# A change to a kernel

A Trainium2 kernel in Tile. Each change is traced through the code before it is run; then its result is given, and at the end why.

## The inputs

From the reference program:

~~~python
D_MODEL = 1024
BATCH = 1
SEQ = 256
DEPTH = 2
GRID_W = 64
CTX_LEN = 256
N_MIXERS = 2
S5_H = 16
S5_G = D_MODEL // S5_H
S5_P = 64
DT_MIN, DT_MAX = 1e-3, 1e-1
POOL_WINDOWS = (2, 4, 8, 16)
POOL_G = len(POOL_WINDOWS)
POOL_DG = D_MODEL // POOL_G
N_EXPERTS = 16
N_EXPERT_GROUPS = 4
EXPERTS_PER_GROUP = N_EXPERTS // N_EXPERT_GROUPS
TOP_K = 2
D_FF = 1024
N_S5_LAYERS = (DEPTH + 1) // 2
N_POOL_LAYERS = DEPTH // 2
DN_ALPHA = (2 * DEPTH) ** 0.25
DN_BETA = (8 * DEPTH) ** -0.25
LN_EPS = 1e-5
kernel_name = 'hybrid_s5_pool_moe_dit'
_drawn_inputs = setup_inputs
def setup_inputs(seed: int = 0) -> dict:
    key = jax.random.key(seed)
    ks = jax.random.split(key, 26)
    f32 = jnp.float32
    def nrm(k, shape, s):
        return jax.random.normal(k, shape, f32) * s
    D, G, P, H, E, F = D_MODEL, S5_G, S5_P, S5_H, N_EXPERTS, D_FF
    n_idx = jnp.arange(P, dtype=f32)
    return {
        'x': nrm(ks[0], (BATCH, SEQ, D), 1.0),
        'c': nrm(ks[1], (BATCH, D), 1.0),
        'ctx': nrm(ks[2], (BATCH, CTX_LEN, D), 1.0),
        'c_ctx': nrm(ks[3], (D,), 1.0),
        'mod_w': nrm(ks[4], (DEPTH, D, 6 * D), 0.5 * D ** -0.5),
        'mod_b': nrm(ks[5], (DEPTH, 6 * D), 0.02),
        'ln_g': 1.0 + nrm(ks[6], (DEPTH, 2, D), 0.02),
        'ln_b': nrm(ks[7], (DEPTH, 2, D), 0.02),
        's5_lam_re': -0.5 + nrm(ks[8], (N_S5_LAYERS, 2, G, P), 0.01),
        's5_lam_im': math.pi * n_idx + nrm(ks[9], (N_S5_LAYERS, 2, G, P), 0.01),
        's5_log_dt': jax.random.uniform(ks[10], (N_S5_LAYERS, 2, G), f32, math.log(DT_MIN), math.log(DT_MAX)),
        's5_b_re': nrm(ks[11], (N_S5_LAYERS, 2, G, P, H), (2 * H) ** -0.5),
        's5_b_im': nrm(ks[12], (N_S5_LAYERS, 2, G, P, H), (2 * H) ** -0.5),
        's5_c_re': nrm(ks[13], (N_S5_LAYERS, 2, G, H, P), P ** -0.5),
        's5_c_im': nrm(ks[14], (N_S5_LAYERS, 2, G, H, P), P ** -0.5),
        's5_d': nrm(ks[15], (N_S5_LAYERS, D), 1.0),
        's5_w_val': nrm(ks[16], (N_S5_LAYERS, D, D), DN_BETA * D ** -0.5),
        's5_w_gate': nrm(ks[17], (N_S5_LAYERS, D, D), D ** -0.5),
        'pool_w': nrm(ks[18], (N_POOL_LAYERS, POOL_G, POOL_DG, POOL_DG), DN_BETA * POOL_DG ** -0.5),
        'pool_scale': 1.0 + nrm(ks[19], (N_POOL_LAYERS, D), 0.02),
        'router_w': nrm(ks[20], (D, E), D ** -0.5),
        'router_b': nrm(ks[21], (E,), 0.01),
        'moe_w_gate': nrm(ks[22], (DEPTH, E, D, F), D ** -0.5),
        'moe_w_up': nrm(ks[23], (DEPTH, E, D, F), D ** -0.5),
        'moe_w_down': nrm(ks[24], (DEPTH, E, F, D), DN_BETA * F ** -0.5),
    }
def setup_inputs(seed=0):
    import zlib
    import numpy as np
    out = dict(_drawn_inputs(seed))
    spreads = {}
    factors = {'ctx': 64.0,
     'c_ctx': 64.0,
     'mod_b': 3.007,
     's5_lam_re': 64.0,
     's5_lam_im': 49.224,
     's5_log_dt': 64.0,
     's5_b_re': 64.0,
     's5_b_im': 64.0,
     's5_c_re': 64.0,
     's5_c_im': 64.0,
     's5_w_gate': 3.102,
     'pool_scale': 78.056,
     'router_b': 7.971}
    for name, (base, spread) in spreads.items():
        noise = np.random.default_rng([zlib.crc32(name.encode()), seed]).standard_normal(out[name].shape)
        drawn = base * np.exp(spread * noise) if base else spread * noise
        out[name] = __import__('jax').numpy.asarray(drawn.astype(out[name].dtype))
    for name, factor in factors.items():
        out[name] = (out[name] * factor).astype(out[name].dtype)
    return out
~~~

## The kernel

This version passes the check below. Parts that the changes do not touch are left out, as marked.

~~~python
import math
from contextlib import ExitStack, nullcontext
import numpy as np
import concourse.bass as bass
import concourse.tile as tile
from concourse import mybir
F32 = mybir.dt.float32
I32 = mybir.dt.int32
AF = mybir.ActivationFunctionType
OP = mybir.AluOpType
AX = mybir.AxisListType
PSUM = bass.MemoryType.PSUM
NE = 16
ALPHA = 4.0 ** 0.25
EPS = 1e-5
LAYER = 12 * NE
WINDOWS = (2, 4, 8, 16)
MOD_BUFS = 6
PLAN = ("z1 S5 W0 m W1 m t0 W2 m z0 t1 m l6 S6 t2 m l7 S7 W3 m x0 m r0 r1 r2 r3 g0 "
        "m r4 r5 r6 r7 g1 t3 m u0 x1 m r8 r9 m r10 r11 g2 r12 r13 m r14 r15 g3 u1")
SLOTS = 19
G1, A2, B2, G2, LG0, LB0, LG1, LB1 = range(8)
A1, B1 = 16, 17
CONST = (("ident", 128), ("tri", 128), ("ones", 128), ("iota", 64), ("jlt", 16),
         ("rowmask", 32), ("rowscale", 1), ("fold", 4),
         ("pickl", 131), ("pickc", 131), ("eye16", 16))
COFF = {}
# ... lines 28 to 31 left out
CW, CK = _o, COFF["pickl"][0]
def constants():
    p = np.arange(128)
    c = {}
    c["ident"] = np.eye(128)
    c["tri"] = p[:, None] < p[None, :]
    c["ones"] = np.ones((128, 128))
    c["iota"] = np.broadcast_to(np.arange(64), (128, 64))
    c["jlt"] = np.broadcast_to((np.arange(4)[None, :] < np.arange(4)[:, None]).reshape(16), (128, 16))
    h = p % 16
# ... lines 42 to 46 left out
    c["rowscale"] = np.where(np.isin(p % 32, [LG0, LB0, LG1, LB1, 8 + LG0, 8 + LB0]), ALPHA, 1.0).astype(np.float32)
    rows = [[A2, B2], [A1, B1], [8 + A2, 8 + B2]]
    c["fold"] = np.stack([np.isin(p % 32, t) for t in rows] + [p % 32 != 8 + G1], 1)
    out = np.concatenate([np.asarray(c[n], np.float32).reshape(128, w) for n, w in CONST], 1)
    return np.ascontiguousarray(out)
def pool_matrices():
    def box(n, k):
        t = np.arange(n)
        lo = np.clip(t - k // 2, 0, n)
        hi = np.clip(t + k - k // 2, 0, n)
        m = (t[None, :] >= lo[:, None]) & (t[None, :] < hi[:, None])
        return m / (hi - lo)[:, None]
# ... lines 59 to 65 left out
def layouts(a):
    o = {}
    A = lambda n: np.asarray(a[n])
    x, ctx = A("x")[0], A("ctx")[0]
    xr = x.reshape(32, 8, 64, 16)
    xu = np.concatenate([t[:, ::-1].transpose(1, 3, 2, 0) for t in (ctx.reshape(32, 8, 64, 16), xr)], 3).reshape(128, 8, 512)
    o["xr"] = x.reshape(32, 8, 1024).transpose(1, 0, 2).reshape(2, 128, 1024).transpose(1, 0, 2)
    o["cc"] = np.stack([A("c")[0].reshape(8, 128).T, A("c_ctx").reshape(8, 128).T], 1)
    par = lambda v: v.reshape(2, 2, 16, 2, 64).transpose(3, 4, 1, 0, 2).reshape(128, 64)
    ld = np.broadcast_to(A("s5_log_dt")[0][:, :, None], (2, 64, 64))
    o["lam"] = np.stack([par(A("s5_lam_re")[0]), par(A("s5_lam_im")[0]), par(ld)], 1)
    mat = lambda names, order: np.stack([A(n)[0].reshape(order[0]).transpose(order[1]) for n in names], 1)
    bb = mat(("s5_b_re", "s5_b_im"), ((2, 8, 4, 2, 64, 16), (3, 4, 1, 0, 2, 5))).reshape(2, 2, 64, 8, 128)
    cm = mat(("s5_c_re", "s5_c_im"), ((2, 8, 4, 2, 16, 64), (3, 5, 1, 0, 2, 4))).reshape(2, 2, 64, 8, 128)
    fl = lambda m: m.transpose(0, 2, 3, 1, 4).reshape(128, 8, 256)
    o["pk"] = np.concatenate([xu, fl(bb), fl(cm)], 2).transpose(1, 0, 2)
    o["dq"] = A("s5_d")[0].reshape(8, 128).T
    mw, mb = A("mod_w"), A("mod_b")
    mws, mbs = [], []
    for i in range(2):
        w = mw[i].reshape(8, 128, 6, 1024)
        b = mb[i].reshape(6, 1024)
        if i == 0:
            w, b = w.copy(), b.copy()
            w[:, :, :2] = w[:, :, :2].reshape(8, 128, 2, 64, 16).transpose(0, 1, 2, 4, 3).reshape(8, 128, 2, 1024)
            b[:2] = b[:2].reshape(2, 64, 16).transpose(0, 2, 1).reshape(2, 1024)
        mws.append(w.reshape(8, 128, 3, 2, 4, 256).transpose(2, 0, 1, 4, 3, 5).reshape(3, 8, 128, 2048))
        mbs.append(b.reshape(3, 2, 4, 256).transpose(0, 2, 1, 3).reshape(3, 4, 512))
    o["mw"] = np.stack(mws)
    o["mb"] = np.stack(mbs).reshape(24, 512)
    g, b = A("ln_g"), A("ln_b")
    v = np.zeros((4, 32, 256), np.float32)
    for i in range(2):
        for r, t in ((LG0, g[i, 0]), (LB0, b[i, 0]), (LG1, g[i, 1]), (LB1, b[i, 1])):
            v[:, 8 * i + r] = t.reshape(4, 256)
    for r, t in ((A2, g[0, 0]), (B2, b[0, 0]), (A1, g[0, 1]), (B1, b[0, 1]), (8 + A2, g[1, 0]), (8 + B2, b[1, 0]), (8 + G1, A("pool_scale")[0])):
        v[:, r] = t.reshape(4, 256)
    o["vec"] = v.reshape(128, 256)
    glu = lambda w: w.reshape(2, 8, 4, 16, 4, 256).transpose(4, 1, 3, 0, 2, 5).reshape(4, 128, 2048)
    o["glu"] = np.stack([glu(A("s5_w_gate")[0]), glu(A("s5_w_val")[0])])
    o["pw"] = A("pool_w")[0].reshape(8, 128, 256).transpose(1, 0, 2).reshape(128, 2, 1024)
    o["rw"] = A("router_w").reshape(8, 128, 16).transpose(1, 0, 2)
    o["rb"] = np.broadcast_to(A("router_b"), (128, 16))
    o["wg"], o["wu"], o["wd"] = A("moe_w_gate"), A("moe_w_up"), A("moe_w_down")
    o["cst"] = constants()
    o["qm"] = pool_matrices()
    return {k: np.ascontiguousarray(v) for k, v in o.items()}
class Kernel:
    def __init__(s, tc, d, out):
        s.tc, s.nc, s.d, s.out = tc, tc.nc, d, out
    def pool(s, name, bufs=1, **kw):
        return s.stack.enter_context(s.tc.tile_pool(name=name, bufs=bufs, **kw))
    def t2(s, name):
        return s.work.tile([128, 512], F32, tag="t2", name=name, bufs=13)
    def slab(s, name):
        s.nslab += 1
        return s.big.tile([128, 2, 1024], F32, tag=f"big{s.nslab % SLOTS}", name=name)
    def bank(s, tag="m"):
        return s.ps.tile([128, 512], F32, tag=tag, name="ps_" + tag, bufs=2 if tag == "m" else 1)
    def run(s):
        nc, tc = s.nc, s.tc
        with ExitStack() as s.stack:
            s.keep = s.pool("keep")
            s.ps = s.pool("ps", space=PSUM)
            s.small()
            with ExitStack() as st:
                s.mixer_s5(st)
            s.accp = s.pool("accp", space=PSUM)
            s.work = s.pool("work", reuse_waits="tile")
            s.big = s.pool("big", reuse_waits="tile")
            s.nslab = s.nload = 0
            s.W = []
# ... lines 138 to 143 left out
    def small(s):
        nc = s.nc
        s.cst = s.keep.tile([128, CK], F32, name="cst")
        s.C = {n: s.cst[:, a:b] for n, (a, b) in COFF.items() if b <= CK}
        s.vec = [s.keep.tile([128, 256], F32, name=f"vec{i}") for i in range(2)]
        s.cond = [s.keep.tile([128, 8, 32], F32, name=f"cond{i}") for i in range(2)]
        s.shift = s.keep.tile([128, 256], F32, name="shift")
        s.rw = s.keep.tile([128, 8, 16], F32, name="rw")
        s.rb = s.keep.tile([128, 16], F32, name="rb")
    def mod_setup(s):
        nc = s.nc
        for i, t in enumerate(s.cond):
            nc.scalar.activation(t[:, :, 0:16], s.cc[:, 0, :, None].to_broadcast([128, 8, 16]), AF.Silu)
            nc.scalar.activation(t[:, :, 16:32], s.cc[:, 1 - i, :, None].to_broadcast([128, 8, 16]), AF.Silu)
    def mod_step(s, i, p, k):
        nc = s.nc
        w = s.mod_tiles(s.d["mw"][i, p, k])
        def go(ps):
            for q in range(4):
                c = 4 * (3 * i + p) + q
                if k == 0:
                    nc.tensor.matmul(ps[32 * q:32 * q + 32], s.C["ident"][0:24, c:c + 1].to_broadcast([24, 32]), s.mb, start=True, stop=False, skip_group_check=True)
                last = nc.tensor.matmul(ps[32 * q:32 * q + 32], s.cond[i][:, k, :], w[q], start=False, stop=k == 7, skip_group_check=True)
            return last
        return go
    def mod_halves(s, src):
        w = []
        for h in range(2):
            t = s.mp.tile([128, 1024], F32, tag="mw", name="mw", bufs=MOD_BUFS)
            s.fetch(t, src[:, 1024 * h:1024 * h + 1024])
            w += [t[:, 0:512], t[:, 512:1024]]
        return w
    def mod_big(s, src):
        t = s.slab("mod").rearrange("p a b -> p (a b)")
        s.nc.sync.dma_start(t, src)
        return [t[:, 512 * q:512 * q + 512] for q in range(4)]
# ... lines 180 to 195 left out
    def fetch(s, dst, src):
        with s.behind(s.fetched):
            s.fetched = s.nc.sync.dma_start(dst, src)
    def behind(s, ins):
        return nullcontext() if ins is None else s.tc.issue_after(ins.ins)
    def mod_go(s, pe=None, act=None, n=1):
        for _ in range(n):
            try:
                s.mods.send((pe, act))
            except StopIteration:
                return
        return s.mod_last
    def mod_start(s):
        nc = s.nc
        nc.scalar.dma_start(s.vec[0], s.d["vec"])
        nc.scalar.dma_start(s.rw, s.d["rw"])
        nc.scalar.dma_start(s.rb, s.d["rb"])
        nc.gpsimd.tensor_scalar(s.vec[0], s.vec[0], s.C["rowscale"], None, op0=OP.mult)
        nc.gpsimd.tensor_copy(s.vec[1], s.vec[0])
    def mod_fold(s, i, p, ps, act):
        A, P = s.nc.scalar, s.nc.gpsimd
        vec, m, t = s.vec[i], [ps[:, 0:256], ps[:, 256:512]], s.mod_vec()
        with s.behind(act):
            def put(row, v):
                A.activation(t[:, 0], v, AF.Copy, scale=s.C["rowmask"][:, row:row + 1])
                return t[:, 0], OP.add
            def fold(v, j, bias=1.0):
                A.activation(t[:, 1], v, AF.Identity, scale=j, bias=bias)
                return t[:, 1], OP.mult
# ... lines 225 to 233 left out
    def spread(s, row, n, tag="m", ps=None):
        ps = s.bank(tag) if ps is None else ps
        for q in range(2):
            r = 32 * (2 * n + q) + row
            s.nc.tensor.matmul(ps[:, q * 256:(q + 1) * 256], s.C["ident"][:, r:r + 1].to_broadcast([128, 128]), s.vec[row >= 8], start=True, stop=True)
        return ps
    def columns(s, rows, name):
        n = len(rows)
        ps = s.bank("m")
        idt = s.C["ident"].rearrange("p (q r) -> p q r", r=32)
        for half in range(2):
            s.nc.tensor.matmul(ps[:, half * 4 * n:(half + 1) * 4 * n], s.vec[rows[0] >= 8][:, half * 128:(half + 1) * 128], idt[:, :, rows[0]:rows[0] + n], start=True, stop=True)
        t = s.work.tile([128, n, 8], F32, tag=name, name=name)
        s.nc.vector.tensor_copy(t.rearrange("p v (q h) -> p h q v", h=2), ps[:, 0:8 * n].rearrange("p (h q v) -> p h q v", h=2, q=4))
        return t
    def exp(s, T, out, x):
        v = s.nc.vector
        xc, t, r, q = T("e0"), T("e1"), T("e2"), T("e3")
        ti = s.tp.tile([128, 64], I32, tag="ei", name="ei")
# ... lines 253 to 270 left out
        rest, src = 2 * math.pi, x
# ... lines 272 to 278 left out
        def horner(o, cf):
            v.tensor_scalar(o, z, cf[0], None, op0=OP.mult)
            for c in cf[1:]:
                v.scalar_tensor_tensor(o, o, c, z, op0=OP.add, op1=OP.mult)
# ... lines 283 to 290 left out
    def mixer_s5(s, st):
        nc, tc, C = s.nc, s.tc, s.C
        v, P = nc.vector, nc.gpsimd
        p1, pe, pf, s.mp, pu = [st.enter_context(tc.tile_pool(name="s5" + n, bufs=1)) for n in "aefmu"]
        lam = p1.tile([128, 3, 64], F32, name="lam")
        s.fetched = nc.sync.dma_start(lam, s.d["lam"])
        s.cc = p1.tile([128, 2, 8], F32, name="cc")
        nc.scalar.dma_start(s.cc, s.d["cc"])
        S = p1.tile([128, 64, 2, 2, 2, 16], F32, name="S")
        dq = p1.tile([128, 8], F32, name="dq")
        coef = p1.tile([128, 5, 2, 2, 2, 32], F32, name="coef")
        dd = p1.tile([128, 8, 16], F32, name="dd")
        pw = pe.tile([128, 3, 9, 64], F32, name="pw")
        bz = pe.tile([128, 6, 2, 2, 4, 2, 16], F32, name="bz")
        nc.gpsimd.memset(bz, 0.0)
        sel = pe.tile([128, 2, 2, 64], F32, name="sel")
        U = pu.tile([128, 64, 64], F32, name="U")
        s.mod_setup()
        s.mod_tiles = s.mod_halves
        s.mod_vec = lambda: s.mp.tile([128, 2, 256], F32, tag="mv", name="mv")
        pr = ExitStack()
        pc = pr.enter_context(tc.tile_pool(name="s5r", bufs=1, side="right"))
        G = pc.tile([128, 3, 9, 64], F32, name="G")
        px = pr.enter_context(tc.tile_pool(name="s5x", space=PSUM, bufs=2))
        pd = st.enter_context(tc.tile_pool(name="s5d", bufs=1, space=bass.MemoryType.DRAM))
        st2 = ExitStack()
        p0 = st2.enter_context(tc.tile_pool(name="s5t", bufs=1, side="right"))
        s.tp = p0
        s.mb = p1.tile([24, 512], F32, name="mb")
        nc.scalar.dma_start(s.mb, s.d["mb"])
        nc.scalar.dma_start(s.cst, s.d["cst"][:, 0:CK])
        cst = pe.tile([128, CW - CK], F32, name="cst5")
        nc.scalar.dma_start(cst, s.d["cst"][:, CK:])
        C.update({n: cst[:, a - CK:b - CK] for n, (a, b) in COFF.items() if a >= CK})
        def part(ch):
            s.fetch(U[:, 8 * ch:8 * ch + 8].rearrange("p g c -> p (g c)"), s.d["pk"][ch][:, 0:512])
            t = pc.tile([128, 256], F32, tag="pb", name="pb", bufs=3)
            s.fetch(t, s.d["pk"][ch][:, 512:768])
            return t
        def second(ch):
            t = pe.tile([128, 256], F32, tag="pl", name="pl", bufs=5)
            s.fetch(t, s.d["pk"][ch][:, 768:1024])
            return t
# ... lines 334 to 342 left out
        T = lambda n: p0.tile([128, 64], F32, tag="t_" + n, name="t_" + n)
# ... lines 344 to 355 left out
        def big(tag, w):
            t = p0.tile([128, 9 * 64], F32, tag=tag, name=tag)
            return t[:, 0:w * 64].rearrange("p (a b) -> p a b", b=64)
        def cmul(orr, oi, a, b, w):
            x1, x2 = big("c0", w), big("c1", w)
            v.tensor_tensor(x1, a[0], b[0], OP.mult)
            v.tensor_tensor(x2, a[1], b[1], OP.mult)
            y1, y2 = big("c2", w), big("c3", w)
            v.tensor_tensor(y1, a[0], b[1], OP.mult)
            v.tensor_tensor(y2, a[1], b[0], OP.mult)
            v.tensor_tensor(orr, x1, x2, OP.subtract)
            v.tensor_tensor(oi, y1, y2, OP.add)
# ... lines 368 to 372 left out
        den, nr, fr, fi, t2 = T("den"), T("nr"), T("fr"), T("fi"), T("t2")
# ... lines 374 to 391 left out
        p2 = pr.enter_context(tc.tile_pool(name="s5b", bufs=1, side="right", reuse_waits="tile"))
        def factor(i, r, im):
            r, im = [x.rearrange("p (f c) -> p f c", f=2) for x in (r, im)]
            P.tensor_copy(coef[:, i, :, 0], r[:, :, None].to_broadcast([128, 2, 2, 32]))
            P.tensor_copy(coef[:, i, :, 1, 0], im)
            P.tensor_scalar(coef[:, i, :, 1, 1], im, -1.0, None, op0=OP.mult)
# ... lines 398 to 411 left out
        sh = [128, 4, 9, 16]
        sh2 = [128, 4, 8, 16]
        def cols(ch, d):
            c = 32 * (ch // 4) + 16 * d + 4 * (ch % 4)
            return slice(c, c + 4)
        def modulated(ch):
            uc = U[:, 8 * ch:8 * ch + 8, 0:32]
            v.tensor_tensor(uc, uc, sel[:, 0, 1, 8 * ch:8 * ch + 8, None].to_broadcast([128, 8, 32]), OP.mult)
            v.tensor_tensor(uc, uc, sel[:, 0, 0, 8 * ch:8 * ch + 8, None].to_broadcast([128, 8, 32]), OP.add)
            for g in range(8 * ch, 8 * ch + 8):
                nc.scalar.activation(U[:, g, 32:64], U[:, g, 32:64], AF.Identity, bias=sel[:, 1, 0, g:g + 1], scale=sel[:, 1, 1, g:g + 1])
        def states(hf):
            Sf = S.rearrange("p t f r d g -> p t f (r d g)")[:, :, hf]
            for i in range(5):
# ... lines 426 to 429 left out
                for a in range(0, n, 4):
                    m = min(n, 4)
                    tr = p1.tile([128, 4, 2, 64], F32, tag="tr", name="tr", bufs=2)[:, 0:m]
# ... lines 433 to 440 left out
            for t in range(31, 62):
                pq = p1.tile([128, 2, 2, 32], F32, tag=f"pq{hf}", name="pq")
# ... lines 443 to 449 left out
        def fill(ch):
            if ch > 4:
                next(scans[0])
        def added(ch, pk):
            hf, g0 = ch // 4, 4 * (ch % 4)
            bb = pk.rearrange("p (r d g h) -> p r d g h", r=2, d=2, g=4)
            x2 = pc.tile([128, 2, 2, 4, 16], F32, tag="xb", name="xb", bufs=2)
            v.tensor_tensor(x2[:, 0], bb[:, 0], bb[:, 1], OP.add)
            v.tensor_tensor(x2[:, 1], bb[:, 1], bb[:, 0], OP.subtract)
            for d in range(2):
                col = cols(ch, d)
                def gs(r):
                    a = G[:, r, :, col] if d == 0 else G[:, r, ::-1, col]
                    return a.rearrange("p s g -> p g s")[:, :, :, None].to_broadcast(sh)
                wide = lambda t: t[:, :, None, :].to_broadcast(sh)
                k1 = p2.tile(sh, F32, tag="k1", name="k1", bufs=2)
                w1 = p2.tile([128, 2] + sh[1:], F32, tag="w1", name="w1", bufs=2)
# ... lines 467 to 479 left out
                sp = px.tile([128, 512], F32, tag="sp", name="sp")
                for r in range(2):
                    tp = px.tile([128, 512], F32, tag="tp", name="tp") if r else s.bank("m")
                    for g in range(4):
                        nc.tensor.transpose(tp[:, g * 128:(g + 1) * 128], w1[:, r, g, 1 - d:9 - d].rearrange("p s h -> p (s h)"), C["ident"])
                    wt = p2.tile([128, 512], F32, tag="w1t", name="w1t", bufs=4)
# ... lines 486 to 501 left out
        def factors(ch, pk):
            cm = pk.rearrange("p (r d g h) -> p r d g h", r=2, d=2, g=4)
            x2 = pe.tile([128, 2, 2, 4, 16], F32, tag="xc", name="xc")
            P.tensor_tensor(x2[:, 0], cm[:, 0], cm[:, 1], OP.subtract)
            P.tensor_tensor(x2[:, 1], cm[:, 0], cm[:, 1], OP.add)
            if ch == 0:
                w = s.keep.tile([128, 2, 2] + sh2[1:], F32, tag="xh", name="w2_0")
            else:
                w = (pf if ch < 4 else pu if ch < 6 else p3).tile([128, 2, 2] + sh2[1:], F32, name=f"w2_{ch}")
            w2.append(w)
            for d in range(2):
                e = P
                col = cols(ch, d)
                def as_(r):
                    a = pw[:, r, 0:8, col] if d == 0 else pw[:, r, 7::-1, col]
                    return a.rearrange("p s g -> p g s")[:, :, :, None].to_broadcast(sh2)
                wide = lambda t: t[:, :, None, :].to_broadcast(sh2)
                k1 = pe.tile(sh2, F32, tag="q1", name="q1")
# ... lines 520 to 524 left out
        def lags(ch):
# ... lines 526 to 534 left out
                nc.tensor.matmul(kp[32 * g:32 * g + 32, 112:128], C["ident"][:, 32 * g:32 * g + 32], dd[:, ch], start=False, stop=True, skip_group_check=True)
            ka = pe.tile([128, 240], F32, tag="ka", name="ka", bufs=2)
            kas.append((nc.scalar.copy(ka, kp[:, 0:240]), ka))
            return last
        def spill(ch, act=None):
            dst = kd[ch // 2][ch % 2]
            if act is None:
                s.fetch(dst, kas[ch][1])
            else:
                with s.behind(act):
                    nc.scalar.dma_start(dst, kas[ch][1])
        def windows(qt):
            t = p3.tile([128, 16, 128], F32, tag="tz", name="tz", bufs=2)
            for i in range(8):
                s.fetch(t[16 * i:16 * i + 16], kd[qt][:, :, 16 * i:16 * i + 128].rearrange("c (g h) x -> h (c g) x", h=16))
            tz.append(t)
        def within(qt):
            for g in range(16):
                q, mq = g % 4, 4 * qt + g // 4
                last = nc.tensor.matmul(y[qt][32 * q:32 * q + 32, (mq % 4) * 128:(mq % 4 + 1) * 128], U[:, 16 * qt + g, 32:64], tz[qt][:, g], start=mq % 4 == 0, stop=False, skip_group_check=True)
            return last
        tz, kas = [], []
        kd = [pd.tile([2, 128, 240], F32, name=f"kd{qt}") for qt in range(4)]
        modulated(0)
        for ch in range(8):
# ... lines 560 to 572 left out
            if ch < 5:
                if ch == 0:
                    a8 = [pw[:, 0, 8], pw[:, 1, 8]]
                else:
                    sq = p1.tile([128, 8, 64], F32, tag="tr", name="sq", bufs=2)
# ... lines 578 to 585 left out
        yp = st.enter_context(tc.tile_pool(name="s5y", bufs=1, space=PSUM))
        y = [yp.tile([128, 512], F32, name=f"y{i}") for i in range(4)]
        p3 = st.enter_context(tc.tile_pool(name="s5c", bufs=1, side="right", reuse_waits="tile"))
        X = [S.rearrange("p t f r d g -> p (t f r d g)")[:, 0:2048].rearrange("p (m k) -> p m k", k=32), U[:, :, 0:32]]
        def cleared(d):
            for g2 in range(2):
                rows = slice(64 * g2, 64 * g2 + 64)
                x = X[d][rows, 32 - 32 * g2:64 - 32 * g2].rearrange("p m (a b) -> p m a b", a=2)
                act = nc.scalar.copy(x, bz[rows, 0, 0, 0, 0, 1 - g2][:, None, None].to_broadcast([64, 32, 2, 16]))
            return act
        def collected(hf, d, t0, t1, e):
            for g2 in range(2):
                rows = slice(64 * g2, 64 * g2 + 64)
                x = X[d][rows, 32 * g2:32 * g2 + 32].rearrange("p c (r g) -> p c r g", r=2)
                x = (x[:, ::-1] if d else x)[:, t0:t1]
                ins = (nc.scalar.copy if e else v.tensor_copy)(x, S[rows, 31 + t0:31 + t1, hf, :, d])
            return ins
        def readout(mq):
            for d in range(2):
                for r in range(2):
                    for h in range(2):
                        gp = 2 * mq + h
                        k = 16 * r + gp % 16
                        last = nc.tensor.matmul(y[mq // 4][64 * h:64 * h + 64, (mq % 4) * 128:(mq % 4 + 1) * 128], X[d][:, :, k],
                                                w2[gp // 4][:, d, r, gp % 4].rearrange("p s h -> p (s h)"), start=False, stop=d == 1 and r == 1, skip_group_check=True)
            return last
        def gelu(b):
            return nc.scalar.activation(yg[:, :, 4 * b:4 * b + 4].rearrange("p j m h -> p m j h"), y[b].rearrange("p (m j h) -> p m j h", m=4, j=8), AF.Gelu_apprx_tanh)
        def turned(hf):
            for q in range(4):
                rows = slice(32 * q, 32 * q + 32)
                p = s.bank("m")[:, 0:256]
                for j in range(8):
                    nc.tensor.transpose(p[:, 32 * j:32 * j + 32], yg[rows, j, 8 * hf:8 * hf + 8].rearrange("p m h -> p (m h)"), C["ident"][rows, 32 * q:32 * q + 32])
                (nc.scalar.copy if q % 2 else v.tensor_copy)(s.yT[:, 4 * hf + q], p)
# ... lines 621 to 627 left out
        yg = p3.tile([128, 8, 16, 16], F32, tag="tz", name="yg", bufs=2)
        s.yT = s.keep.tile([128, 8, 256], F32, tag="xh", name="yT")
# ... lines 630 to 649 left out
    def glu(s):
# ... lines 651 to 658 left out
        for tb in range(2):
# ... lines 660 to 668 left out
        for tb in range(2):
# ... lines 670 to 685 left out
        with s.behind(act):
            nc.scalar.activation(s.work.tile([1, 1], F32, tag="rs0", name="rs")[0:1], s.C["ones"][0:1, 0:1], AF.Sqrt)
# ... lines 688 to 690 left out
    def gauge(s, tb, after=None):
        nc, work, v = s.nc, s.work, s.nc.vector
        st = work.tile([128, 2, 6], F32, tag=f"st{tb}", name="st")
        mv = work.tile([128, 2], F32, tag=f"mv{tb}", name="mv")
        rs = work.tile([128, 1], F32, tag=f"rs{tb}", name="rs")
# ... lines 696 to 703 left out
    def norm(s):
        nc, work, v = s.nc, s.work, s.nc.vector
        s.xh = s.keep.tile([128, 2, 1024], F32, tag="xh", name="xh")
        nm = work.tile([128, 1], F32, tag="nm", name="nm")
        m, rs = s.gauge(0)
        v.scalar_tensor_tensor(nm, m, -1.0, rs, op0=OP.mult, op1=OP.mult)
        for n in range(2):
            cols = slice(n * 512, (n + 1) * 512)
            nc.scalar.activation(s.xh[:, 0, cols], s.part(0, n), AF.Identity, bias=nm, scale=rs)
        m, rs = s.gauge(1)
        for n in range(2):
            cols = slice(n * 512, (n + 1) * 512)
            v.tensor_scalar(s.xh[:, 1, cols], s.part(1, n), m, rs, op0=OP.subtract, op1=OP.mult)
    def scales(s, row):
        return [s.spread(row, n, t) for n, t in enumerate("gu")]
    def quarters(s):
        s.acc = [[s.accp.tile([128, 512], F32, tag=f"acc{tb}{n}", name="acc") for n in range(2)] for tb in range(2)]
        s.part = lambda tb, n: s.acc[tb][n]
    def accumulate(s, row):
        s.quarters()
        for tb in range(2):
            for q in range(4):
                r = 32 * q + row
                s.nc.tensor.matmul(s.acc[tb][q // 2][:, (q % 2) * 256:(q % 2 + 1) * 256], s.C["ident"][:, r:r + 1].to_broadcast([128, 128]), s.vec[row >= 8], start=q % 2 == 0, stop=False, skip_group_check=True)
    def residual(s, row):
        for n in range(2):
            a = s.spread(row, n)
            for tb in range(2):
                x = s.t2("x")
                s.nc.vector.tensor_tensor(x, s.xh[:, tb, n * 512:(n + 1) * 512], a, OP.mult)
                s.nc.tensor.matmul(s.acc[tb][n], s.C["ident"], x, start=False, stop=False, skip_group_check=True)
    def finish_prepare(s):
        t = s.slab("fab")
        s.fab = [t[:, i, n * 512:(n + 1) * 512] for i in range(2) for n in range(2)]
        for i, row in enumerate((LG1, LB1)):
            for n, ps in enumerate(s.scales(8 + row)):
                s.nc.scalar.copy(s.fab[2 * i + n], ps)
    def finish(s):
        nc, v, P = s.nc, s.nc.vector, s.nc.gpsimd
        a, b = s.fab[:2], s.fab[2:]
        o = s.out.rearrange("(c b j) d -> b j c d", b=2, j=4)
        out = s.keep.tile([128, 2, 1024], F32, tag="xh", name="out")
        cols = [slice(n * 512, (n + 1) * 512) for n in range(2)]
        g0 = s.gauge(0)
        nm = s.work.tile([128, 1], F32, tag="nm", name="nm")
# ... lines 749 to 760 left out
        for tb, n in ((0, 0), (1, 0), (0, 1), (1, 1)):
# ... lines 762 to 794 left out
        for tb in range(2):
# ... lines 796 to 801 left out
    def load(s, upto):
        while s.nload < min(upto, 2 * LAYER + 2):
            n = s.nload
            s.nload += 1
            t = s.slab(f"w{n}")
            s.W.append(t)
            if n == LAYER:
                src = s.d["qm"]
            elif n == LAYER + 1:
                src = s.d["pw"]
            else:
                i, n = (0, n) if n < LAYER else (1, n - LAYER - 2)
                e, k, q = n // 12, n // 4 % 3, n % 4
                src = s.d[("wg", "wu", "wd")[k]][i, e, 256 * q:256 * q + 256].rearrange("(k p) n -> p k n", p=128)
            if s.nload == 2 * LAYER + 2:
                s.nc.sync.dma_start(t[:, 0], src[:, 0])
                t, src = t[:, 1], src[:, 1]
            s.loaded = s.nc.sync.dma_start(t, src)
    def prepare(s, i):
        nc, work = s.nc, s.work
        v = nc.vector
        ab = s.columns([8 * i + A2, 8 * i + B2], f"ab{i}")
        s.AB[i] = ab
        s.rwa = work.tile([128, 9, 16], F32, tag="rwa", name="rwa")
        v.memset(s.rwa[:, 8], 0.0)
        v.tensor_tensor(s.rwa[:, 0:8], s.rw, ab[:, 0, :, None].to_broadcast([128, 8, 16]), OP.mult)
        ps = s.bank("m")
        for k in range(8):
            nc.tensor.matmul(ps[:, 0:16], ab[:, 1, k:k + 1].to_broadcast([128, 128]), s.rw[:, k, :], start=k == 0, stop=k == 7)
        s.rba = work.tile([128, 16], F32, tag="rba", name="rba")
        v.tensor_tensor(s.rba, ps[:, 0:16], s.rb, OP.add)
    def gains(s, i):
        nc, work = s.nc, s.work
        ps = s.bank("m")
        for q in range(4):
            r = 32 * q + 8 * i + G2
            nc.tensor.matmul(ps[64 * (q // 2):64 * (q // 2) + 64, (q % 2) * 256:(q % 2 + 1) * 256], s.C["ident"][:, r:r + 1].to_broadcast([128, 64]), s.vec[i], start=True, stop=True, skip_group_check=True)
        s.gain = work.tile([128, 512], F32, tag="gain", name="gain")
        nc.scalar.copy(s.gain, ps)
        ps = s.bank("m")
        for q in range(4):
            r = 32 * q + 8 * i + G2
            nc.tensor.matmul(ps[32 * q:32 * q + 32, 0:256], s.C["ident"][:, r:r + 1].to_broadcast([128, 32]), s.vec[i], start=True, stop=True, skip_group_check=True)
        s.gain4 = work.tile([128, 256], F32, tag="gain4", name="gain4")
        nc.scalar.copy(s.gain4, ps[:, 0:256])
    def route(s, shift):
        nc, work, C = s.nc, s.work, s.C
        hT = []
        for k in range(8):
            if k % 2 == 0:
                p = s.bank("mmgu"[k // 2])
            for tb in range(2):
                last = nc.tensor.transpose(p[:, (k % 2) * 256 + tb * 128:][:, :128], s.xh[:, tb, k * 128:(k + 1) * 128], C["ident"])
            if k % 2 == 1:
                t = s.t2("hT")
                (nc.vector.tensor_copy if k % 4 == 1 else nc.scalar.copy)(t, p)
                hT.append(t.rearrange("p (k t) -> p k t", k=2))
        lq = s.bank("m")[:, 0:256]
        s.mod_go(last, None, 2)
        for k in range(8):
            q = 32 * (k % 4)
            nc.tensor.matmul(lq[q:q + 32], s.rwa[:, k:k + 2].rearrange("p a b -> p (a b)"), hT[k // 2][:, k % 2], start=k < 4, stop=k >= 4, skip_group_check=True)
        lt = s.t2("lt")[:, 0:256]
        nc.vector.tensor_copy(lt, lq)
        lp = s.bank("m")
        for tb in range(2):
            last = nc.tensor.matmul(lp[:, tb * 16:tb * 16 + 16], lt[:, tb * 128:(tb + 1) * 128], C["rowmask"][:, 0:16], start=True, stop=True)
        with s.behind(last):
            s.accumulate(shift)
        s.mod_go(last, None, 4)
        T = lambda n, shape: work.tile([128] + shape, F32, tag="r_" + n, name="r_" + n)
        v = nc.vector
        l = T("l", [2, 16])
        v.tensor_tensor(l, lp[:, 0:32].rearrange("p (a b) -> p a b", a=2), s.rba[:, None, :].to_broadcast([128, 2, 16]), OP.add)
        mx = T("mx", [2])
        v.tensor_reduce(mx, l, axis=AX.X, op=OP.max)
        v.tensor_tensor(l, l, mx[:, :, None].to_broadcast([128, 2, 16]), OP.subtract)
        ex = T("ex", [2, 16])
        nc.scalar.activation(ex, l, AF.Exp)
# ... lines 881 to 885 left out
        def rank(x, n, nm):
            a = x[:, :, None, :].to_broadcast([128, n, 4, 4])
            b = x[:, :, :, None].to_broadcast([128, n, 4, 4])
            t = work.tile([128, 256], F32, tag="aTb", name="rank")[:, 0:32 * n]
            gt, eq = [t[:, 16 * n * j:16 * n * j + 16 * n].rearrange("p (a i j) -> p a i j", i=4, j=4) for j in range(2)]
            v.tensor_tensor(gt, a, b, OP.is_gt)
            v.tensor_tensor(eq, a, b, OP.is_equal)
            v.tensor_tensor(eq, eq, C["jlt"].rearrange("p (i j) -> p i j", i=4)[:, None].to_broadcast([128, n, 4, 4]), OP.mult)
            v.tensor_tensor(gt, gt, eq, OP.add)
            c = T("c" + nm, [n, 4])
            v.tensor_reduce(c, gt, axis=AX.X, op=OP.add)
            return c
# ... lines 898 to 908 left out
        M = T("M", [8, 4])
        v.tensor_tensor(M, m, bb, OP.mult)
        M2 = M.rearrange("p (a g) b -> p a (g b)", a=2)
        rp = s.bank("m")
        nc.tensor.matmul(rp[:, 0:16], C["tri"], M2[:, 0], start=True, stop=True)
        nc.tensor.matmul(rp[:, 16:32], C["ones"], M2[:, 0], start=True, stop=False)
        nc.tensor.matmul(rp[:, 16:32], C["tri"], M2[:, 1], start=False, stop=True)
        nc.tensor.matmul(rp[:, 32:48], C["ones"], M2[:, 0], start=True, stop=False)
        nc.tensor.matmul(rp[:, 32:48], C["ones"], M2[:, 1], start=False, stop=True)
        s.rm = T("rm", [2, 16])
        v.scalar_tensor_tensor(s.rm.rearrange("p a b -> p (a b)"), rp[:, 0:32], 1.0, M.rearrange("p a b -> p (a b)"), op0=OP.add, op1=OP.mult)
        v.tensor_scalar(s.rm, s.rm, 1.0, None, op0=OP.subtract)
        s.cnt = work.tile([1, 16], I32, tag="cnt", name="cnt")
        v.tensor_copy(s.cnt, rp[0:1, 32:48])
        v.tensor_tensor(ws, ws, bb, OP.mult)
        den = T("den", [2])
# ... lines 925 to 928 left out
    def dispatch(s, p):
        nc, work, C, v = s.nc, s.work, s.C, s.nc.vector
        sh = [128, 2, 2, 64]
        P = work.tile(sh, F32, tag="P", name="P", bufs=2)
        PW = work.tile(sh, F32, tag="PW", name="PW", bufs=2)
        pick = lambda t: t[:, :, 2 * p:2 * p + 2, None].to_broadcast(sh)
        v.tensor_tensor(P, C["iota"][:, None, None, :].to_broadcast(sh), pick(s.rm), OP.is_equal)
        v.tensor_tensor(PW, P, pick(s.Wt), OP.mult)
        XT = []
        for h in range(2):
            xp = s.bank("m").rearrange("p (k t) -> p k t", k=4)
            for k in range(4):
                for tb in range(2):
                    nc.tensor.matmul(xp[:, k], s.xh[:, tb, (4 * h + k) * 128:(4 * h + k + 1) * 128], P[:, tb].rearrange("p e t -> p (e t)"), start=tb == 0, stop=tb == 1)
            t = s.t2("XT").rearrange("p (k t) -> p k t", k=4)
            col = lambda r: s.ab[:, r, 4 * h:4 * h + 4, None].to_broadcast([128, 4, 128])
            v.tensor_tensor(t, xp, col(0), OP.mult)
            v.tensor_tensor(t, t, col(1), OP.add)
            XT.append(t)
        return XT, PW
    def back(s, PW):
        nc = s.nc
        pp = s.bank("m")
        for tb in range(2):
            nc.tensor.transpose(pp[:, tb * 128:(tb + 1) * 128], PW[:, tb].rearrange("p e t -> p (e t)"), s.C["ident"])
        PT = s.work.tile([128, 256], F32, tag="PT", name="PT", bufs=2)
        nc.scalar.copy(PT, pp[:, 0:256])
        return PT
    def product(s, X, w, tag, m):
        g = s.bank(tag)
        c = 8 * m
        for k in range(8):
            for n in range(128 // m):
                s.nc.tensor.matmul(g[m * n:m * n + m, 0:c], X(k), w[k // 2][:, k % 2, n * c:(n + 1) * c], start=k == 0, stop=k == 7)
        return g[:, 0:c]
    def gated(s, X, w, m):
        g = s.product(X, w[0], "g", m)
        sg = s.t2("sg")[:, 0:8 * m]
        s.nc.scalar.activation(sg, g, AF.Silu)
        u = s.product(X, w[1], "u", m)
        a = s.t2("a")[:, 0:8 * m]
        s.nc.vector.tensor_tensor(a, sg, u, OP.mult)
        return a
    def parts(s, t, m):
        n = m // 16
        return lambda k: t[:, (k % n) * 128 + (k // n) * m:(k % n) * 128 + (k // n) * m + m]
    def turn(s, a, m, t=None):
        nc = s.nc
        n = m // 16
        p = s.bank("m")
        for j in range(n):
            nc.tensor.transpose(p[:, j * 128:(j + 1) * 128], a[:, j * 128:(j + 1) * 128], s.C["ident"])
        t = s.t2("aT")[:, 0:8 * m] if t is None else t
        nc.scalar.copy(t, p[:, 0:8 * m])
        return s.parts(t, m)
    def scatter(s, PT, ys, stop):
        for tb in range(2):
            for n in range(2):
                s.nc.tensor.matmul(s.acc[tb][n], PT[:, tb * 128:(tb + 1) * 128], ys[n], start=False, stop=stop, skip_group_check=True)
    def more(s, e, w, base):
        nc, work, C, v = s.nc, s.work, s.C, s.nc.vector
        rm = work.tile([128, 2, 1], F32, tag="rmb", name="rmb")
        v.tensor_scalar(rm, s.rm[:, :, e:e + 1], base, None, op0=OP.subtract)
        sh = [128, 2, 32]
        P = work.tile(sh, F32, tag="Pb", name="Pb")
        PW = work.tile(sh, F32, tag="PWb", name="PWb")
        v.tensor_tensor(P, C["iota"][:, None, 0:32].to_broadcast(sh), rm.to_broadcast(sh), OP.is_equal)
        v.tensor_tensor(PW, P, s.Wt[:, :, e:e + 1].to_broadcast(sh), OP.mult)
        xp = s.bank("m")[:, 0:256].rearrange("p (k t) -> p k t", k=8)
        for k in range(8):
            for tb in range(2):
                nc.tensor.matmul(xp[:, k], s.xh[:, tb, k * 128:(k + 1) * 128], P[:, tb], start=tb == 0, stop=tb == 1)
        XT = s.t2("XTb")[:, 0:256].rearrange("p (k t) -> p k t", k=8)
        v.tensor_tensor(XT, xp, s.ab[:, 0, :, None].to_broadcast([128, 8, 32]), OP.mult)
        v.tensor_tensor(XT, XT, s.ab[:, 1, :, None].to_broadcast([128, 8, 32]), OP.add)
        pp = s.bank("m")
        for tb in range(2):
            nc.tensor.transpose(pp[0:32, tb * 128:(tb + 1) * 128], PW[:, tb], C["ident"])
        nc.scalar.copy(s.PTb, pp[0:32, 0:256])
        return s.gated(lambda k: XT[:, k], w, 32)
    def put(s, X, w):
        y = s.product(X, w, "m", 32)
        ys = [s.t2("ysb")[0:32] for n in range(2)]
        for q in range(4):
            rows = slice(32 * q, 32 * q + 32)
            s.nc.vector.tensor_tensor(ys[q // 2][:, (q % 2) * 256:(q % 2 + 1) * 256], y[rows], s.gain4[rows], OP.mult)
        s.scatter(s.PTb, ys, False)
    def overflow(s, e, w):
        tc, nc = s.tc, s.nc
        with s.behind(s.loaded):
            cnt = nc.values_load(s.cnt[0:1, e:e + 1], min_val=0, max_val=256)
        s.PTb = s.work.tile([32, 256], F32, tag="PTb", name="PTb")
        s.aTb = s.work.tile([128, 256], F32, tag="aTb", name="aTb")
        with tc.If(cnt > 64):
            with tc.If(cnt > 96):
                nc.vector.memset(s.base, 96.0)
                with tc.For_i(0, (cnt - 65) // 32, 1):
                    s.put(s.turn(s.more(e, w, s.base), 32), w[2])
                    nc.vector.tensor_scalar(s.base, s.base, 32.0, None, op0=OP.add)
            s.turn(s.more(e, w, 64.0), 32, s.aTb)
        return cnt
    def rest(s, cnt, w):
        with s.tc.If(cnt > 64):
            s.put(s.parts(s.aTb, 32), w[2])
    def moe(s, i):
        if i == 0:
            s.prepare(i)
        s.ab = s.AB[i]
        s.norm()
        s.route(8 * i + LB0)
        s.base = s.work.tile([128, 1], F32, tag="base", name="base")
        nxt = s.dispatch(0)
        s.gains(i)
        pend = None
        for p in range(NE // 2):
            XT, PW = nxt
            ys = [s.t2("ys") for n in range(2)]
            for h in range(2):
                e = 2 * p + h
                n = i * (LAYER + 2) + 12 * e
                s.load(n + SLOTS)
                w = [s.W[n + 4 * k:n + 4 * k + 4] for k in range(3)]
                if h == 0 and pend:
                    s.scatter(*pend, False)
                cnt = s.overflow(e, w)
                a = s.gated(lambda k: XT[k // 4][:, k % 4, 64 * h:64 * h + 64], w, 64)
                if e == 5:
                    s.residual(8 * i + LG0)
                if e == 7 and i == 0:
                    s.prepare(1)
                    s.pc = s.columns([A1], "pc")
                if h == 1 and p < NE // 2 - 1:
                    nxt = s.dispatch(p + 1)
                t = s.turn(a, 64)
                if h == 0:
                    PT = s.back(PW)
                if i and e == NE - 2:
                    s.finish_prepare()
                y = s.product(t, w[2], "m", 64)
                for m in range(2):
                    s.nc.vector.tensor_tensor(ys[m][64 * h:64 * h + 64], y[64 * m:64 * m + 64], s.gain[64 * m:64 * m + 64], OP.mult)
                s.rest(cnt, w)
            pend = (PT, ys)
        s.scatter(*pend, True)
        if i == 0:
            s.load(LAYER + SLOTS)
def kernel(**inputs):
    import concourse.bacc as bacc
    from concourse.bass_utils import run_bass_kernel_spmd
    nc = bacc.Bacc("TRN2", target_bir_lowering=False, num_devices=1)
    arr = layouts(inputs)
    d = {k: nc.dram_tensor("in_" + k, v.shape, F32, kind="ExternalInput").ap() for k, v in arr.items()}
    out = nc.dram_tensor("out0", (256, 1024), F32, kind="ExternalOutput").ap()
    with tile.TileContext(nc) as tc:
        Kernel(tc, d, out).run()
    r = run_bass_kernel_spmd(nc, [{"in_" + k: v for k, v in arr.items()}], core_ids=[0])
    return r.results[0]["out0"].reshape(1, 256, 1024)
~~~

## The check

Each version is built for the chip and then run in the instruction-level simulator with its race detector on. The run must end, and the outputs must be finite and agree with the reference within bounds. A version can fail by a data race, a semaphore race, a deadlock, NaN or inf, wrong values, a read of memory that it has not written, or a refusal by the build. The simulator fills memory that was never written with NaN and refuses most reads of bytes that still belong to an earlier tile. Tile gives a tile its slot at its first write; tiles of one tag take their slots in the order in which the code first writes them, while other ready work may be reordered; a deadlock over slots is found when the kernel is built. The race detector takes semaphore waits and drains, with what follows from them, as order. Queue order serves between TensorE's matmuls and transposes, except in the row-tile case below; on another engine it does not order a compute instruction's write after an earlier compute instruction's read, whatever the distance. It also counts as data races, when nothing orders them, two engines on one PSUM bank and 32-partition quadrant, reads included; two matmuls from different row tiles of one tiling mode into one bank and quadrant; and two Pool instructions in which different Q7 cores both read or both write the same 16 partitions, the cores being counted from each operand's start partition. A wait on an engine's compute instruction covers its earlier compute instructions. Most reads of SBUF or PSUM bytes last written under another tensor's name are refused, padding included.

## Change 1, to the kernel above

~~~diff
--- before.py
+++ after.py
@@ -18,6 +18,7 @@
 MOD_BUFS = 6
 PLAN = ("z1 S5 W0 m W1 m t0 W2 m z0 t1 m l6 S6 t2 m l7 S7 W3 m x0 m r0 r1 r2 r3 g0 "
         "m r4 r5 r6 r7 g1 t3 m u0 x1 m r8 r9 m r10 r11 g2 r12 r13 m r14 r15 g3 u1")
+BRANCH = (mybir.EngineType.PE, mybir.EngineType.Activation, mybir.EngineType.DVE)
 SLOTS = 19
 G1, A2, B2, G2, LG0, LB0, LG1, LB1 = range(8)
 A1, B1 = 16, 17
@@ -985,58 +986,50 @@
         for tb in range(2):
             for n in range(2):
                 s.nc.tensor.matmul(s.acc[tb][n], PT[:, tb * 128:(tb + 1) * 128], ys[n], start=False, stop=stop, skip_group_check=True)
-    def more(s, e, w, base):
+    def more(s, e, w, base, m):
         nc, work, C, v = s.nc, s.work, s.C, s.nc.vector
         rm = work.tile([128, 2, 1], F32, tag="rmb", name="rmb")
-        v.tensor_scalar(rm, s.rm[:, :, e:e + 1], base, None, op0=OP.subtract)
-        sh = [128, 2, 32]
-        P = work.tile(sh, F32, tag="Pb", name="Pb")
-        PW = work.tile(sh, F32, tag="PWb", name="PWb")
-        v.tensor_tensor(P, C["iota"][:, None, 0:32].to_broadcast(sh), rm.to_broadcast(sh), OP.is_equal)
+        v.tensor_scalar(rm, s.rm[:, :, e:e + 1], float(base), None, op0=OP.subtract)
+        sh = [128, 2, m]
+        P = work.tile([128, 2, 64], F32, tag="Pb", name="Pb")[:, :, 0:m]
+        PW = work.tile([128, 2, 64], F32, tag="PWb", name="PWb")[:, :, 0:m]
+        v.tensor_tensor(P, C["iota"][:, None, 0:m].to_broadcast(sh), rm.to_broadcast(sh), OP.is_equal)
         v.tensor_tensor(PW, P, s.Wt[:, :, e:e + 1].to_broadcast(sh), OP.mult)
-        xp = s.bank("m")[:, 0:256].rearrange("p (k t) -> p k t", k=8)
+        xp = s.bank("m")[:, 0:8 * m].rearrange("p (k t) -> p k t", k=8)
         for k in range(8):
             for tb in range(2):
                 nc.tensor.matmul(xp[:, k], s.xh[:, tb, k * 128:(k + 1) * 128], P[:, tb], start=tb == 0, stop=tb == 1)
-        XT = s.t2("XTb")[:, 0:256].rearrange("p (k t) -> p k t", k=8)
-        v.tensor_tensor(XT, xp, s.ab[:, 0, :, None].to_broadcast([128, 8, 32]), OP.mult)
-        v.tensor_tensor(XT, XT, s.ab[:, 1, :, None].to_broadcast([128, 8, 32]), OP.add)
+        XT = s.t2("XTb")[:, 0:8 * m].rearrange("p (k t) -> p k t", k=8)
+        v.tensor_tensor(XT, xp, s.ab[:, 0, :, None].to_broadcast([128, 8, m]), OP.mult)
+        v.tensor_tensor(XT, XT, s.ab[:, 1, :, None].to_broadcast([128, 8, m]), OP.add)
         pp = s.bank("m")
         for tb in range(2):
-            nc.tensor.transpose(pp[0:32, tb * 128:(tb + 1) * 128], PW[:, tb], C["ident"])
-        nc.scalar.copy(s.PTb, pp[0:32, 0:256])
-        return s.gated(lambda k: XT[:, k], w, 32)
-    def put(s, X, w):
-        y = s.product(X, w, "m", 32)
-        ys = [s.t2("ysb")[0:32] for n in range(2)]
-        for q in range(4):
-            rows = slice(32 * q, 32 * q + 32)
-            s.nc.vector.tensor_tensor(ys[q // 2][:, (q % 2) * 256:(q % 2 + 1) * 256], y[rows], s.gain4[rows], OP.mult)
-        s.scatter(s.PTb, ys, False)
-    def overflow(s, e, w):
-        tc, nc = s.tc, s.nc
-        with s.behind(s.loaded):
-            cnt = nc.values_load(s.cnt[0:1, e:e + 1], min_val=0, max_val=256)
-        s.PTb = s.work.tile([32, 256], F32, tag="PTb", name="PTb")
-        s.aTb = s.work.tile([128, 256], F32, tag="aTb", name="aTb")
-        with tc.If(cnt > 64):
-            with tc.If(cnt > 96):
-                nc.vector.memset(s.base, 96.0)
-                with tc.For_i(0, (cnt - 65) // 32, 1):
-                    s.put(s.turn(s.more(e, w, s.base), 32), w[2])
-                    nc.vector.tensor_scalar(s.base, s.base, 32.0, None, op0=OP.add)
-            s.turn(s.more(e, w, 64.0), 32, s.aTb)
-        return cnt
-    def rest(s, cnt, w):
+            nc.tensor.transpose(pp[0:m, tb * 128:(tb + 1) * 128], PW[:, tb], C["ident"])
+        PT = s.t2("PTb")[0:m, 0:256]
+        nc.scalar.copy(PT, pp[0:m, 0:256])
+        a = s.gated(lambda k: XT[:, k], w, m)
+        y = s.product(s.turn(a, m), w[2], "m", m)
+        ys = [s.t2("ysb")[0:m] for n in range(2)]
+        gain = s.gain if m == 64 else s.gain4
+        for q in range(128 // m):
+            rows, c = slice(m * q, m * q + m), 8 * m * q
+            v.tensor_tensor(ys[c // 512][:, c % 512:c % 512 + 8 * m], y[rows], gain[rows], OP.mult)
+        s.scatter(PT, ys, False)
+    def overflow(s, cnt, e, w):
         with s.tc.If(cnt > 64):
-            s.put(s.parts(s.aTb, 32), w[2])
+            s.more(e, w, 64, 32)
+            with s.tc.If(cnt > 96):
+                s.more(e, w, 96, 32)
+                with s.tc.If(cnt > 128):
+                    s.more(e, w, 128, 64)
+                    s.more(e, w, 192, 64)
     def moe(s, i):
         if i == 0:
             s.prepare(i)
+        nc = s.nc
         s.ab = s.AB[i]
         s.norm()
         s.route(8 * i + LB0)
-        s.base = s.work.tile([128, 1], F32, tag="base", name="base")
         nxt = s.dispatch(0)
         s.gains(i)
         pend = None
@@ -1048,10 +1041,11 @@
                 n = i * (LAYER + 2) + 12 * e
                 s.load(n + SLOTS)
                 w = [s.W[n + 4 * k:n + 4 * k + 4] for k in range(3)]
+                cnt = nc.values_load(s.cnt[0:1, e:e + 1], engines=BRANCH, min_val=0, max_val=256)
                 if h == 0 and pend:
                     s.scatter(*pend, False)
-                cnt = s.overflow(e, w)
                 a = s.gated(lambda k: XT[k // 4][:, k % 4, 64 * h:64 * h + 64], w, 64)
+                s.overflow(cnt, e, w)
                 if e == 5:
                     s.residual(8 * i + LG0)
                 if e == 7 and i == 0:
@@ -1067,7 +1061,6 @@
                 y = s.product(t, w[2], "m", 64)
                 for m in range(2):
                     s.nc.vector.tensor_tensor(ys[m][64 * h:64 * h + 64], y[64 * m:64 * m + 64], s.gain[64 * m:64 * m + 64], OP.mult)
-                s.rest(cnt, w)
             pend = (PT, ys)
         s.scatter(*pend, True)
         if i == 0:
~~~

### Trace

1. The diff, hunk by hunk.
- Hunk 1 adds `BRANCH` = PE, Activation, DVE.
- Hunk 2, `more`: takes `m` (32 or 64) and a constant `base`. `Pb` and `PWb` become [128,2,64] tiles sliced to `0:m`. `PT` moves from tag `PTb` to a `t2` tile. `put` is merged in, with `gain` or `gain4` chosen by `m`.
- Hunk 2, `overflow`: three nested `tc.If` replace the `For_i` loop. `rest`, `s.aTb`, `s.PTb` and `s.behind(s.loaded)` go.
- Hunk 2, `moe`: removes `s.base` and adds `nc`.
- Hunk 3 moves `values_load` ahead of the scatter with `engines=BRANCH`. `overflow` now follows the main `gated`.
- Hunk 4 removes `s.rest(cnt, w)`.

2. Do the chunks cover all ranks? The main path takes ranks 0..63. The calls take 64..95, 96..127, 128..191 and 192..255.
- cnt = 80 runs the first call only.
- cnt = 110 runs two calls.
- cnt = 150 runs all four. In the last, `rm - 192` is negative for every token, so `is_equal` against `iota` 0..63 gives `P = 0` and `PW = 0`, and the scatter adds zeros times finite values.
- Unrouted tokens have `rm = -1` and match nothing. `iota` is 64 wide, so `0:m` is in range.

3. Shapes in `more` for m = 64.
- `xp` is `[:, 0:512]` viewed as 8 x 64, one full 2 KiB bank. Each k group writes 64 columns with `start=tb == 0`, and its two matmuls finish in program order before the next group starts. The Trainium skill, "PSUM — Partial Sum Buffer", states that `first_mm` clears bits and not data, so earlier groups keep their values.
- `P[:, tb]` is a contiguous run of m elements in a row of 128. For m = 32 only columns 0..31 and 64..95 are written, and only those are read.
- The transpose input `PW[:, tb]` is [128,64], and the output `pp[0:64, tb*128:...]` is fp32 in PSUM.
- `PT` is [64,256], written by `nc.scalar.copy` before `scatter` reads `PT[:, tb*128:...]` as lhsT with K = 64.

4. The gain loop.
- m = 64: `product` has c = 512 and n = 0,1, so `y` rows 0..63 hold output columns 0..511 and rows 64..127 hold 512..1023. q = 0 gives c = 0 and `ys[0][:, 0:512]`. q = 1 gives c = 512 and `ys[1][:, 0:512]`. `s.gain` rows `64*(q//2)` hold the same halves, as `gains` writes them.
- m = 32: q = 0..3 gives c = 0, 256, 512, 768, so the targets are `ys[0][0:256]`, `ys[0][256:512]`, `ys[1][0:256]`, `ys[1][256:512]`, each with the matching 32 rows of `gain4`.
- Each instruction has one PSUM input and one SBUF input, both starting at `m*q`, so the rule on two SBUF inputs in different quadrants is not touched. Both `ys` tiles are fully written on `0:m` before the scatter.

5. Row tiles in `scatter`. The new scatters have K = 32 or 64 with both operands at partition 0, so all sit in row tile 0. Their neighbours into `acc` are full K = 128 matmuls or other row-0 matmuls. The Trainium skill, "TensorE: Matmul & The Clock Gate", states that matmuls start and end in program order. All use `start=False` onto banks opened by `accumulate`, and the `stop=True` scatter still comes last.

6. PSUM slots inside the `If`.
- Tags `g` and `u` have one slot each. The main `gated` writes both before `overflow`. Their readers, the Silu and `tensor_tensor(a, sg, u)`, precede the block and depend on nothing in it, so the slots come free.
- Tag `m` has two slots. No `m` tile is live across the block: `y` of the previous expert was read by the `ys` multiply.
- Inside, `xp`, `pp`, the `turn` bank and `y` are each evacuated by an instruction that needs no later `m` tile.

7. Slots of tag `t2`, `bufs=13`. Tiles held across the block, with a reader after it:
- h = 0: `XT[0]` and `XT[1]` (read at h = 1) and `a`. The `pend` tiles are read by the scatter before the block. The new `ys` pair is unwritten and has no slot. Total 3.
- h = 1: `ys[0]`, `ys[1]` (rows 0..63 written at h = 0) and `a`. `XT` has its last reader in the preceding `gated`. The total is 3, or 5 if `XT` is still counted.

One `more` call writes 7 tiles: XTb, PTb, sg, a, aT and two ysb. XTb dies after `gated` and sg after the multiply. All seven are dead after that call's scatter. Even with no reuse within one call, 5 + 7 = 12 ≤ 13.

Four calls write 28 tiles in all, so slots must be reused across the nesting. The last reader of every such tile is in the block that wrote it, ahead of the inner `If`. The two m = 64 calls share one block with 14 tiles, and the second call waits only on releases from the first. No tile waits on a reader that comes after it. How the builder places releases at nested blocks is not printed, and the Trainium skill does not say.

8. One-slot tags. `rmb`, `Pb` and `PWb` are rewritten by each call, and their readers (`is_equal`, the multiply into `PW`, the gather matmuls, the transposes) lie in the previous call. The `aTb` tag remains only for `rank` in `route`.

9. Is `engines=BRANCH` enough? The blocks hold matmuls and transposes on PE, `nc.scalar.copy` and Silu on ACT, and `tensor_scalar`/`tensor_tensor` on DVE. They hold no DMA and no GpSimd instruction, and the `For_i` with its all-engine barrier is gone. The weights `w` are loaded outside by `s.load`, and Tile tracks them as inputs. Whether `tc.If` demands the value on other engines is not printed.

10. Removed waits. `s.behind(s.loaded)` added only a NoSync order on the sync queue, which no longer loads the count. `s.cnt` is written by `v.tensor_copy(s.cnt, rp[0:1, 32:48])` in `route`, before any load, and Tile tracks that read. The next write comes in layer 1's `route`, on a new tile of the tag. The overflow now reads `w[2]` earlier, and the main `product(t, w[2], ...)` is now its last reader.

11. Space. `Pb` and `PWb` grow 256 B each. `PTb` (1024 B) and `base` go, so SBUF use shrinks.

12. Weighing. The indices, shapes and gain layouts agree in steps 2 to 4, and no fault is certain. The remaining risks are a slot deadlock on `t2` across the nested blocks and the narrowed engine set, both of which rest partly on builder code that is not printed. The riskiest new access is the `t2` allocation of `PT` and `ys` while `a` is held across the block. It closes on `bufs=13` and on `s.scatter(PT, ys, False)` ending each call. The forecast is a pass.

Verdict before the run: it passes the check (chance of passing: 66 in 100).

### Result

The version deadlocked.

~~~text
DeadlockException: Deadlock detected!
Tile acc_13073 (needed by I-13079, InstMatmult from kernel.py::239) is waiting for a slot of tag 'acc10' of pool 'accp' (bufs=1); all of that tag's slots are held by acc_2903.
Tile acc_13074 (needed by I-13085, InstMatmult from kernel.py::239) is waiting for a slot of tag 'acc11' of pool 'accp' (bufs=1); all of that tag's slots are held by acc_2904.
Tile PW_5435 (needed by I-5437, InstTensorTensor from kernel.py::937) is waiting for a slot of tag 'PW' (without tag= or offset=, a tile's tag is its name) of pool 'work' (bufs=2); all of that tag's slots are held by PW_2985, PW_4190.
Tile P_6697 (needed by I-6699, InstTensorTensor from kernel.py::936) is waiting for a slot of tag 'P' (without tag= or offset=, a tile's tag is its name) of pool 'work' (bufs=2); all of that tag's slots are held by P_4189, P_5434.
Tile XTb_3102 (needed by I-3078, BassTileConditionalBlock from kernel.py::1019) is waiting for a slot of tag 't2' of pool 'work' (bufs=13); only 3 of that tag's slots are held (by XT_2997, XT_3009, a_3076), but this control-flow block can't start until as many are free as its body uses.
Tile w19_3612 (needed by I-3613, InstDMACopy from kernel.py::820) is waiting for a slot of tag 'big17' of pool 'big' (bufs=1); all of that tag's slots are held by w0_2769.
Tile w20_3614 (needed by I-3615, InstDMACopy from kernel.py::820) is waiting for a slot of tag 'big18' of pool 'big' (bufs=1); all of that tag's slots are held by w1_2771.
Tile w21_3616 (needed by I-3617, InstDMACopy from kernel.py::820) is waiting for a slot of tag 'big0' of pool 'big' (bufs=1); all of that tag's slots are held by w2_2773.
Tile w22_3618 (needed by I-3619, InstDMACopy from kernel.py::820) is waiting for a slot of tag 'big1' of pool 'big' (bufs=1); all of that tag's slots are held by w3_2775.
[cut]
~~~

## Trying a fix

The message says that the block at line 1019 cannot start: tag `t2` has 13 slots, only XT_2997, XT_3009 and a_3076 hold any, and the body uses more than the 10 left. Those three are read after the block. Each `more` call asks for seven `t2` tiles: `XTb`, `PTb`, `sg`, `a`, `aT` and two `ysb`. The four calls in the changed `overflow` name 28. Step 7 counted reuse among them, but the block reserves its use at entry; likely its tiles rotate over all the slots. The P, PW, acc and weight waits printed before the cut likely follow from this. A repair can bound the body's tiles. Seven tiles shared by all calls do so and leave the unprinted users of `t2` and the SBUF total alone.

~~~diff
--- before.py
+++ after.py
@@ -963,10 +963,10 @@
                 s.nc.tensor.matmul(g[m * n:m * n + m, 0:c], X(k), w[k // 2][:, k % 2, n * c:(n + 1) * c], start=k == 0, stop=k == 7)
         return g[:, 0:c]
-    def gated(s, X, w, m):
+    def gated(s, X, w, m, sg=None, a=None):
         g = s.product(X, w[0], "g", m)
-        sg = s.t2("sg")[:, 0:8 * m]
+        sg = (s.t2("sg") if sg is None else sg)[:, 0:8 * m]
         s.nc.scalar.activation(sg, g, AF.Silu)
         u = s.product(X, w[1], "u", m)
-        a = s.t2("a")[:, 0:8 * m]
+        a = (s.t2("a") if a is None else a)[:, 0:8 * m]
         s.nc.vector.tensor_tensor(a, sg, u, OP.mult)
         return a
@@ -987,6 +987,7 @@
             for n in range(2):
                 s.nc.tensor.matmul(s.acc[tb][n], PT[:, tb * 128:(tb + 1) * 128], ys[n], start=False, stop=stop, skip_group_check=True)
-    def more(s, e, w, base, m):
+    def more(s, e, w, base, m, tiles):
         nc, work, C, v = s.nc, s.work, s.C, s.nc.vector
+        xt, pt, sg, at, tt, y0, y1 = tiles
         rm = work.tile([128, 2, 1], F32, tag="rmb", name="rmb")
         v.tensor_scalar(rm, s.rm[:, :, e:e + 1], float(base), None, op0=OP.subtract)
@@ -1000,5 +1001,5 @@
             for tb in range(2):
                 nc.tensor.matmul(xp[:, k], s.xh[:, tb, k * 128:(k + 1) * 128], P[:, tb], start=tb == 0, stop=tb == 1)
-        XT = s.t2("XTb")[:, 0:8 * m].rearrange("p (k t) -> p k t", k=8)
+        XT = xt[:, 0:8 * m].rearrange("p (k t) -> p k t", k=8)
         v.tensor_tensor(XT, xp, s.ab[:, 0, :, None].to_broadcast([128, 8, m]), OP.mult)
         v.tensor_tensor(XT, XT, s.ab[:, 1, :, None].to_broadcast([128, 8, m]), OP.add)
@@ -1006,9 +1007,9 @@
         for tb in range(2):
             nc.tensor.transpose(pp[0:m, tb * 128:(tb + 1) * 128], PW[:, tb], C["ident"])
-        PT = s.t2("PTb")[0:m, 0:256]
+        PT = pt[0:m, 0:256]
         nc.scalar.copy(PT, pp[0:m, 0:256])
-        a = s.gated(lambda k: XT[:, k], w, m)
-        y = s.product(s.turn(a, m), w[2], "m", m)
-        ys = [s.t2("ysb")[0:m] for n in range(2)]
+        a = s.gated(lambda k: XT[:, k], w, m, sg, at)
+        y = s.product(s.turn(a, m, tt[:, 0:8 * m]), w[2], "m", m)
+        ys = [t[0:m] for t in (y0, y1)]
         gain = s.gain if m == 64 else s.gain4
         for q in range(128 // m):
@@ -1018,10 +1019,11 @@
     def overflow(s, cnt, e, w):
         with s.tc.If(cnt > 64):
-            s.more(e, w, 64, 32)
+            tiles = [s.t2(n) for n in ("XTb", "PTb", "sgb", "ab", "aTc", "ysb0", "ysb1")]
+            s.more(e, w, 64, 32, tiles)
             with s.tc.If(cnt > 96):
-                s.more(e, w, 96, 32)
+                s.more(e, w, 96, 32, tiles)
                 with s.tc.If(cnt > 128):
-                    s.more(e, w, 128, 64)
-                    s.more(e, w, 192, 64)
+                    s.more(e, w, 128, 64, tiles)
+                    s.more(e, w, 192, 64, tiles)
     def moe(s, i):
         if i == 0:
~~~

The body now names seven `t2` tiles, first written by the first call. With three held outside, 10 of 13 slots are used, and no SBUF is added. Later calls overwrite the same tiles after their readers, an order that Tile tracks, and each call writes all that it reads. The risk left is in what the deadlock hid: tiles that stay live through nested blocks, the one-slot tags `Pb`, `PWb` and `rmb`, and the `BRANCH` engine set. A pass is more likely than not. Chance of passing: 77 in 100.

The patched version passed the check.

The run confirms that bounding the body's `t2` tiles cures the deadlock, and that the engine set `BRANCH` holds in this check; the patched version was not run on a chip. It does not show how the builder counts a body's use, so the rotation over all the slots stays a guess. The page also does not show which counts the inputs reach, so it does not show whether the inner blocks ran. The patch keeps the change's chunks and nesting, and its calls now share seven tiles, so a write of a later call waits for the earlier call's readers of that tile. No other printed place needs the same mend.

## Why change 1 failed

The rule comes from the message: a control-flow block cannot start until as many slots of a tag are free as its body uses. The try had the cause right.

The earlier kernel also used `t2` inside this `If`, but with 9 tiles (6 in the loop, 3 after it). The block stood before the main `gated`, where by the printed code at most 4 slots were held by tiles read after it, and 13 − 4 = 9.

On a chip. The build stops while the instructions are being ordered, so no program exists and nothing reaches a chip.

The trace in hindsight. Step 7 went wrong. It closed with "slots must be reused across the nesting" and "No tile waits on a reader that comes after it". That treats a tile inside a `tc.If` as taking its slot at its own write, as in straight-line code, while the block asks for its slots before it starts. The bound "5 + 7 = 12 ≤ 13" covers one call, while the outer block holds four.

The printed code gave a warning. The earlier block fitted with no reuse at all; the new one does not, and its innermost level alone has 14 tiles. Step 12 named this risk and dismissed it on `bufs=13`. Its other risk, `engines=BRANCH`, did not come true: the patched version keeps that line and passes.

To carry over. When a change adds tiles inside a `tc.If` or moves the block, count per pool tag all tiles of the whole body, nested blocks included, against `bufs` minus the slots held by outside tiles that are read after the block. If the body's count is the larger and any slot is so held, by a tile whose later reader cannot be reordered ahead of the block, expect a slot deadlock. The count is a safe upper bound: how far the builder allows for reuse inside a body is not shown.
